# A change to a kernel

A Trainium2 kernel in raw Bass. Each change is traced through the code before it is run; then its result is given, and at the end why.

## The inputs

From the reference program:

~~~python
D_MODEL = 1024
BATCH = 1
SEQ = 1024
DEPTH = 1
HEAD_DIM = 64
CONV_WIDTH = D_MODEL // 2
CONV_K = 3
N_Q_HEADS = (D_MODEL // 2) // HEAD_DIM
N_KV_HEADS = 2
Q_PER_KV = N_Q_HEADS // N_KV_HEADS
ATTN_WIDTH = N_Q_HEADS * HEAD_DIM
KV_WIDTH = N_KV_HEADS * HEAD_DIM
MIX_WIDTH = CONV_WIDTH + ATTN_WIDTH
IN_WIDTH = 3 * CONV_WIDTH + ATTN_WIDTH + 2 * KV_WIDTH
WINDOW = 128
BLOCK = 128
N_BUCKETS = 32
MAX_DISTANCE = 128
N_EXPERTS = 32
TOP_K = 4
D_FF = D_MODEL
SWIGLU_LIMIT = 7.0
SWIGLU_ALPHA = 1.702
MOE_BLOCK = 128
EPS = 1e-5
kernel_name = "hymba_conv_swa_sink_t5_moe_block"
_drawn_inputs = setup_inputs
def setup_inputs(seed: int = 0) -> dict:
    key = jax.random.key(seed)
    ks = jax.random.split(key, 20)
    f32 = jnp.float32
    nrm = lambda k, shape, s: jax.random.normal(k, shape, f32) * s
    return {
        "x": nrm(ks[0], (BATCH, SEQ, D_MODEL), 1.0),
        "norm_mix": 1.0 + nrm(ks[1], (DEPTH, D_MODEL), 0.02),
        "w_in": nrm(ks[2], (DEPTH, D_MODEL, IN_WIDTH), D_MODEL ** -0.5),
        "b_in": nrm(ks[3], (DEPTH, IN_WIDTH), 0.02),
        "conv_w": nrm(ks[4], (DEPTH, CONV_K, CONV_WIDTH), CONV_K ** -0.5),
        "q_norm": 1.0 + nrm(ks[5], (DEPTH, HEAD_DIM), 0.02),
        "k_norm": 1.0 + nrm(ks[6], (DEPTH, HEAD_DIM), 0.02),
        "sinks": nrm(ks[7], (DEPTH, N_Q_HEADS), 1.0),
        "rel_bias": nrm(ks[8], (N_BUCKETS, N_Q_HEADS), 0.1),
        "out_norm_conv": 1.0 + nrm(ks[9], (DEPTH, CONV_WIDTH), 0.02),
        "out_norm_attn": 1.0 + nrm(ks[10], (DEPTH, ATTN_WIDTH), 0.02),
        "w_out": nrm(ks[11], (DEPTH, MIX_WIDTH, D_MODEL), MIX_WIDTH ** -0.5),
        "b_out": nrm(ks[12], (DEPTH, D_MODEL), 0.02),
        "norm_ffn": 1.0 + nrm(ks[13], (DEPTH, D_MODEL), 0.02),
        "w_router": nrm(ks[14], (DEPTH, D_MODEL, N_EXPERTS), D_MODEL ** -0.5),
        "b_router": nrm(ks[15], (DEPTH, N_EXPERTS), 0.01),
        "w1": nrm(ks[16], (DEPTH, N_EXPERTS, D_MODEL, 2 * D_FF), D_MODEL ** -0.5),
        "b1": nrm(ks[17], (DEPTH, N_EXPERTS, 2 * D_FF), 0.02),
        "w2": nrm(ks[18], (DEPTH, N_EXPERTS, D_FF, D_MODEL), D_FF ** -0.5),
        "b2": nrm(ks[19], (DEPTH, N_EXPERTS, D_MODEL), 0.02),
    }
def setup_inputs(seed=0):
    import zlib
    import numpy as np
    out = dict(_drawn_inputs(seed))
    spreads = {}
    factors = {'sinks': 5.325, 'b1': 6.852, 'b2': 7.921}
    for name, (base, spread) in spreads.items():
        noise = np.random.default_rng([zlib.crc32(name.encode()), seed]).standard_normal(out[name].shape)
        drawn = base * np.exp(spread * noise) if base else spread * noise
        out[name] = __import__('jax').numpy.asarray(drawn.astype(out[name].dtype))
    for name, factor in factors.items():
        out[name] = (out[name] * factor).astype(out[name].dtype)
    return out
~~~

## The kernel

This version passes the check below. Parts that the changes do not touch are left out, as marked.

~~~python
from contextlib import ExitStack
import numpy as np
import concourse.bass as bass
from concourse import mybir
ALU = mybir.AluOpType
ACT = mybir.ActivationFunctionType
F32 = mybir.dt.float32
BF16 = mybir.dt.bfloat16
I32 = mybir.dt.int32
U32 = mybir.dt.uint32
AX_X = mybir.AxisListType.X
P = 128
D = 1024
S = 1024
NB = S // P
KD = D // P
CW = 512
CC = CW // P
HD = 64
NH = 8
HALF = NH // 2
NKV = 2
AW = NH * HD
KVW = NKV * HD
# ... lines 25 to 28 left out
NE = 32
# ... lines 30 to 40 left out
PW = 256
# ... lines 42 to 46 left out
C_ID, C_TRI, C_IOTA, C_ONES, C_E, C_PART, C_TOK, C_HOT = 0, 128, 256, 512, 640, 672, 673, 721
# ... lines 48 to 74 left out
    def __init__(self, sem, unit=1, credit=0):
        self.sem, self.unit, self.credit = sem, unit, credit
# ... lines 77 to 79 left out
class Steps:
    def __init__(self, sem, per):
        self.sem, self.per, self.n = sem, per, 0
    def did(self, ins):
        ins.then_inc(self.sem, 1)
        self.n += 1
    def value(self, t):
        return t * self.per + self.n
# ... lines 88 to 91 left out
def head_of(s):
    return HALF * (s // HALF) + 2 * (s % 2) + s % HALF // 2
def mixer(nc, x_rows, out_rows, h2_rows, rel_rows, norm_mix, w_in, b_in, conv_w, q_norm, k_norm, sinks,
          rel_bias, out_norm_conv, out_norm_attn, w_out, b_out, norm_ffn, w_router, b_router, const,
          cst, tri_b, ones_b, picked, gates, before):
    ident = cst[:, C_ID:C_ID + P]
    with ExitStack() as ctx:
        def sb(name, shape, dt=F32):
            return ctx.enter_context(nc.sbuf_tensor(name, shape, dt))
        def ps(name, shape):
            return ctx.enter_context(nc.psum_tensor(name, shape, F32))
        all_sems = []
        def sem(name):
            all_sems.append(ctx.enter_context(nc.semaphore(name)))
            return all_sems[-1]
        credited = []
        def event(name, unit=1, credit=0):
            e = Event(sem(name), unit, credit)
            if credit:
                credited.append(e)
            return e
        w_in_sb = sb("w_in_sb", [P, KD, IN_W])
        w_out_sb = sb("w_out_sb", [P, KD, D])
        w_router_sb = sb("w_router_sb", [P, KD, NE])
        norm_ffn_row = sb("norm_ffn_row", [P, D])
# ... lines 117 to 121 left out
        attn_g_col = vectors[:, 36:40]
        q_norm_col = vectors[:, 40:41]
        k_norm_col = vectors[:, 41:42]
        b_qkv_row = sb("b_qkv_row", [P, AW + 2 * KVW])
        b_out_row = sb("b_out_row", [P, D])
        b_router_row = sb("b_router_row", [P, NE])
        q_scale_col = sb("q_scale_col", [P, 1])
        sink_row = sb("sink_row", [P, NH])
        rel_bias_sb = sb("rel_bias_sb", [NBUCKET, NH])
# ... lines 131 to 141 stand in the diff
        qk_sq = sb("qk_sq", [P, AW + KVW])
        qn = sb("qn", [P, AW])
        kn = sb("kn", [P, NKV, 2, HD])
        qT = sb("qT", [P, NH // 2, P])
        kT = sb("kT", [P, NKV, 2, P])
        v_keys = sb("v_keys", [P, 2, KVW])
        conv_u = sb("conv_u", [P, 2, P])
        conv_x = sb("conv_x", [P, CC, P + 2])
        conv_t = sb("conv_t", [P, 3, P])
        conv_y = sb("conv_y", [P, CC, P])
# ... lines 152 to 164 stand in the diff
        best_i = sb("best_i", [P, 8], U32)
        hot = sb("hot", [P, TOP_K, NE])
        hot_g = sb("hot_g", [P, TOP_K, NE])
        used = [0]
# ... lines 169 to 171 left out
        ss_x, ms_x, rstd_x = cols(1), cols(1), cols(1)
        ss_qk, ms_qk, rstd_qk = cols(NH + NKV), cols(NH + NKV), cols(NH + NKV)
        top, neg_top, sink_gap, sink_exp = cols(NH), cols(NH), cols(NH), cols(NH)
        row_sum, denom, rdenom = cols(NH), cols(NH), cols(NH)
        ss_ca, ms_ca, rstd_ca = cols(2), cols(2), cols(2)
        ss_f, ms_f, rstd_f = cols(1), cols(1), cols(1)
# ... lines 178 to 181 left out
        conv_ss = sb("conv_ss", [P, P])
        ps_q = ps("ps_q", [P, 512])
        ps_kv = ps("ps_kv", [P, 512])
        ps_c = ps("ps_c", [P, 2, 512])
        ps_s = ps("ps_s", [P, 2048])
# ... lines 187 to 192 stand in the diff
        qkv_w_loaded = [sem(f"qkv_w_loaded{i}") for i in range(2)]
        conv_w_loaded = [sem(f"conv_w_loaded{c}") for c in range(CC)]
        out_w_loaded = sem("out_w_loaded")
        cleared = sem("buffers_cleared")
# ... lines 197 to 207 left out
        x_squared = event("x_squared")
# ... lines 209 to 216 left out
        v_ready = event("v_ready")
# ... lines 218 to 222 left out
        conv_done = [event(f"conv_done{c}") for c in range(CC)]
        u_ready = [event(f"u_ready{c}") for c in range(CC)]
        conv_out = [event(f"conv_out{c}", 1, 1) for c in range(CC)]
        conv_squared = event("conv_squared")
        conv_scaled = event("conv_scaled")
        conv_summed = event("conv_summed")
        qk_turned = event("qk_turned")
        k_shifted = event("k_shifted")
        qT_ready = event("qT_ready")
        scored = [event(f"scored_{i}") for i in ("first", "second")]
# ... lines 233 to 246 stand in the diff
        res_loaded = event("res_loaded", 16)
        res_biased = event("res_biased")
        conv_mixed = event("conv_mixed")
        attn_mixed = event("attn_mixed")
        x1_ready = event("x1_ready", 1, 1)
        x1_squared = event("x1_squared")
# ... lines 253 to 258 left out
        parts_read = event("parts_read")
        conv_joined = event("conv_joined")
        routed = event("routed")
        logits_read = event("logits_read", 1, 1)
# ... lines 263 to 269 stand in the diff
        ctx.callback(clear_sems, nc, all_sems)
        block = ctx.enter_context(nc.Block())
        early = [
            (rel_const, const[:, C_HOT:C_W]),
            (rel_bias_sb[:], rel_bias),
            (sink_row[:], sinks[0].partition_broadcast(P)),
            (cst[:], const[:, 0:C_HOT]),
            (vector_rows[0:8, :], norm_mix.rearrange("o (k p) -> (o k) p", p=P)),
# ... lines 278 to 284 stand in the diff
            (vector_rows[41:42, HD:P], k_norm),
        ]
        late = [
            (b_out_row[:], b_out[0].partition_broadcast(P)),
# ... lines 289 to 293 left out
        def wait(eng, e, t):
            eng.wait_ge(e.sem, e.of(t))
        @block.sync
        def _(sp):
            w_rows = w_in[0].rearrange("(k p) n -> p k n", p=P)
            sp.dma_start(x_in[:], x_rows[0:P, :]).then_inc(x_loaded.sem, 16)
            for dst, src in early:
                sp.dma_start(dst, src).then_inc(early_loaded, 16)
            for i in range(2):
                part = slice(i * KD // 2, (i + 1) * KD // 2)
                sp.dma_start(w_in_sb[:, part, QKV0:IN_W], w_rows[:, part, QKV0:IN_W]).then_inc(qkv_w_loaded[i], 16)
            sp.dma_start(b_qkv_row[:], b_in[0, QKV0:IN_W].partition_broadcast(P)).then_inc(qkv_b_loaded, 16)
            sp.wait_ge(rel_made, 1)
            sp.dma_start(rel_rows, rel_row).then_inc(rel_stored, 16)
            def load_conv_w(c):
                for j in range(3):
                    first = j * CW + c * P
                    sp.dma_start(w_in_sb[:, :, first:first + P], w_rows[:, :, first:first + P]).then_inc(conv_w_loaded[c], 16)
            load_conv_w(0)
            sp.wait_ge(rel_stored, 16)
            slanted = bass.AP(tensor=rel_rows.tensor, offset=0, ap=[[1, P], [REL_W, NH], [1, 2 * P]])
            sp.dma_start(probs[:], slanted).then_inc(bias_loaded, 16)
            for c in range(1, CC):
# ... lines 317 to 323 stand in the diff
            def load_residual(t):
                wait(sp, x1_ready, t - 1)
                sp.dma_start(x_res[:], x_rows[bass.ds(t * P, P), :]).then_inc(res_loaded.sem, 16)
            with sp.Fori(0, NB - 1) as t:
# ... lines 328 to 331 left out
        def _(pool):
# ... lines 333 to 336 left out
            nc.gpsimd.memset(v_keys[:], 0.0).then_inc(cleared, 1)
# ... lines 338 to 341 left out
            def rsqrt(mean, t, src, dst, done):
                wait(pool, mean, t)
                nc.gpsimd.tensor_tensor(dst, src, minus_half[:, 0:src.shape[1]], ALU.pow).then_inc(done.sem, 1)
# ... lines 345 to 348 left out
            def add_taps_pool(t, c):
# ... lines 350 to 354 left out
                pool.wait_ge(pstep.sem, pstep.value(t))
                pstep.did(nc.gpsimd.tensor_tensor(conv_t[:, 1, :], conv_t[:, 2, :], conv_t[:, 1, :], ALU.add))
                pool.wait_ge(pstep.sem, pstep.value(t))
                nc.gpsimd.tensor_tensor(conv_t[:, 2, :], conv_t[:, 1, :], conv_t[:, 0, :], ALU.add).then_inc(tapped[c].sem, 1)
            def one_block(t, more, first=False):
# ... lines 360 to 362 left out
                if first:
                    wait(pool, biased[1], t)
                    nc.gpsimd.tensor_tensor(bias_all[:, :, 0:P], bias_prev[:],
                                            cst[:, C_ONES:C_ONES + P].unsqueeze(1).broadcast_to([P, NH, P]),
                                            ALU.mult).then_inc(bias_switched, 1)
                add_taps_pool(t, 3)
                for i in range(CC):
                    wait(pool, conv_out[i], t)
                wait(pool, conv_mixed, t - 1)
                nc.gpsimd.tensor_tensor(conv_s[:], conv_y[:], conv_g_col.unsqueeze(2).broadcast_to([P, CC, P]),
# ... lines 373 to 384 left out
                one_block(t, True)
            one_block(NB - 1, False)
        @block.scalar
# ... lines 388 to 394 stand in the diff
                wait(act, qk_ready, n)
                nc.scalar.activation(qk_sq[:], qk[:], ACT.Square).then_inc(qk_squared.sem, 1)
            def add_u_bias(t, c):
                wait(act, conv_done[c], t)
                if c < 2:
                    wait(act, conv_out[c + 2], t - 1)
                else:
# ... lines 402 to 407 stand in the diff
            square_qk(0)
            act.wait_ge(scale_made, 1)
# ... lines 410 to 416 stand in the diff
                nc.scalar.activation(kT[:, :, 1, :], ps_s[:, 512:512 + 2 * P].rearrange("p (v k) -> p v k", v=2),
# ... lines 418 to 439 stand in the diff
                for i in range(2):
                    wait(act, h2_turned[i], t)
                    nc.scalar.copy(h2T[:, 4 * i:4 * i + 4, :], ps_s[:, 512 * i:512 * i + 512].rearrange(
# ... lines 443 to 448 left out
                nc.scalar.activation(exp4, best[:, 0:TOP_K], ACT.Exp, bias=neg_best,
                                     accum_out=sum4).then_inc(best_exped.sem, 1)
# ... lines 451 to 455 left out
        def _(dve):
            def mean(ss, ms, width):
                return nc.vector.tensor_scalar(ms, ss, 1.0 / width, EPS, ALU.mult, ALU.add)
            def x_to_mean(n):
                wait(dve, x_squared, n)
                mean(ss_x, ms_x, D).then_inc(x_mean.sem, 1)
            def read_hT(n, i):
                wait(dve, x_turned[i], n)
                nc.vector.tensor_tensor(hT[:, 4 * i:4 * i + 4, :],
                                        ps_c[:, i, :].rearrange("p (k q) -> p k q", k=4),
                                        norm_mix_col[:, 4 * i:4 * i + 4].unsqueeze(2).broadcast_to([P, 4, P]),
                                        ALU.mult).then_inc(hT_ready[i].sem, 1)
            def read_qkv(n):
# ... lines 469 to 473 left out
                nc.vector.tensor_copy(v_keys[:, 0, :], v_keys[:, 1, :]).then_inc(v_shifted.sem, 1)
                wait(dve, v_shifted, n)
                nc.vector.tensor_tensor(v_keys[:, 1, :], ps_kv[:, KVW:2 * KVW], b_qkv_row[:, AW + KVW:],
                                        ALU.add).then_inc(v_ready.sem, 1)
            def norm_qk(n):
# ... lines 479 to 482 left out
                mean(ss_qk, ms_qk, HD).then_inc(qk_mean.sem, 1)
# ... lines 484 to 492 left out
            def gate_input(t, c):
                wait(dve, conv_done[c], t)
                wait(dve, u_ready[c], t)
                nc.vector.scalar_tensor_tensor(out=conv_x[:, c, 2:], in0=ps_c[:, c % 2, P:2 * P],
                                               scalar=b_in_col[:, CC + c:CC + c + 1], in1=conv_u[:, c % 2, :],
                                               op0=ALU.add, op1=ALU.mult).then_inc(gated[c].sem, 1)
            def add_taps(t, c):
                wait(dve, gated[c], t)
                then_wait(t, nc.vector.tensor_scalar(conv_t[:, 0, :], conv_x[:, c, 2:], conv_w_col[:, 2, c:c + 1],
                                                     None, ALU.mult))
                then_wait(t, nc.vector.scalar_tensor_tensor(
                    out=conv_t[:, 1, :], in0=conv_x[:, c, 1:P + 1], scalar=conv_w_col[:, 1, c:c + 1],
                    in1=conv_t[:, 0, :], op0=ALU.mult, op1=ALU.add))
                nc.vector.scalar_tensor_tensor(
                    out=conv_t[:, 2, :], in0=conv_x[:, c, 0:P], scalar=conv_w_col[:, 0, c:c + 1],
                    in1=conv_t[:, 1, :], op0=ALU.mult, op1=ALU.add).then_inc(tapped[c].sem, 1)
            def gate_output(t, c):
                wait(dve, tapped[c], t)
                nc.vector.scalar_tensor_tensor(out=conv_y[:, c, :], in0=ps_c[:, c % 2, 0:P], scalar=b_in_col[:, c:c + 1],
                                               in1=conv_t[:, 2, :], op0=ALU.add, op1=ALU.mult).then_inc(conv_out[c].sem, 1)
            def then_wait(t, ins):
                vstep.did(ins)
                dve.wait_ge(vstep.sem, vstep.value(t))
            def add_bias(t, i):
                part = slice(i * HALF, (i + 1) * HALF)
                nc.vector.tensor_tensor(probs[:, part, :], ps_heads[:, part, :], bias_all[:, part, :],
                                        ALU.add).then_inc(biased[i].sem, 1)
            def find_top(t, i):
                part = slice(i * HALF, (i + 1) * HALF)
                then_wait(t, nc.vector.tensor_tensor(top[:, part], denom[:, part], sink_slots[:, part], ALU.max))
# ... lines 523 to 528 stand in the diff
            nc.vector.tensor_copy(sink_slots[:].rearrange("p (g b a) -> p g b a", g=2, b=2),
                                  sink_row[:].rearrange("p (g a b) -> p g b a", g=2, b=2)).then_inc(slots_made, 1)
            nc.vector.tensor_copy(rel_bias_slots[:].rearrange("p (g b a) -> p g b a", g=2, b=2),
                                  rel_bias_sb[:].rearrange("p (g a b) -> p g b a", g=2, b=2)).then_inc(slots_made, 1)
            dve.wait_ge(rel_summed, 1)
            nc.vector.tensor_tensor(rel_row, ps_s[0:NH, 0:REL_W], rel_const[0:NH, REL_W:2 * REL_W],
                                    ALU.add).then_inc(rel_made, 1)
            dve.wait_ge(vectors_turned, 1)
            nc.vector.tensor_copy(vectors[:], ps_s[:, 512:554]).then_inc(vectors_ready, 1)
# ... lines 538 to 544 left out
            nc.vector.tensor_copy(bias_prev[:], ps_heads[:, :, 0:P]).then_inc(bias_flipped, 1)
            nc.vector.tensor_copy(bias_all[:, :, P:2 * P], ps_heads[:, :, P:2 * P]).then_inc(bias_flipped, 1)
            dve.wait_ge(bias_flipped, 2)
            nc.vector.tensor_copy(tri_b[:], cst[:, C_TRI:C_TRI + P])
            nc.vector.tensor_copy(ones_b[:], cst[:, C_ONES:C_ONES + P])
# ... lines 550 to 605 stand in the diff
                wait(dve, conv_mixed, t)
# ... lines 607 to 612 stand in the diff
                wait(dve, attn_mixed, t)
                nc.vector.scalar_tensor_tensor(out=x1[:], in0=ps_s[:, D:2 * D], scalar=rstd_ca[:, 1:2],
                                               in1=x1[:], op0=ALU.mult, op1=ALU.add).then_inc(x1_ready.sem, 1)
                if more:
                    read_hT(t + 1, 1)
                wait(dve, x1_squared, t)
                mean(ss_f, ms_f, D).then_inc(f_mean.sem, 1)
                wait(dve, f_rstd, t)
                nc.vector.scalar_tensor_tensor(out=h2[:], in0=x1[:], scalar=rstd_f, in1=norm_ffn_row[:],
# ... lines 622 to 633 left out
                then_wait(t, nc.vector.tensor_tensor(
                    hot[:], cst[:, C_E:C_E + NE].unsqueeze(1).broadcast_to([P, TOP_K, NE]),
                    best_f[:, 0:TOP_K].unsqueeze(2).broadcast_to([P, TOP_K, NE]), ALU.is_equal))
                then_wait(t, nc.vector.tensor_reduce(picked[:, bass.ds(t, 1), :].rearrange("p o e -> p (o e)"),
                                                     hot[:].rearrange("p k e -> p e k"), AX_X, ALU.max))
# ... lines 639 to 642 left out
                then_wait(t, nc.vector.reciprocal(rsum4, sum4))
                then_wait(t, nc.vector.tensor_scalar(gate4, exp4, rsum4, None, ALU.mult))
                then_wait(t, nc.vector.tensor_tensor(hot_g[:], hot[:], gate4.unsqueeze(2).broadcast_to([P, TOP_K, NE]),
# ... lines 646 to 654 left out
        def _(pe):
            def turn_x(n, i):
                for k in range(4 * i, 4 * i + 4):
                    last = pe.transpose(ps_c[:, i, (k % 4) * P:(k % 4 + 1) * P], xn[:, k * P:(k + 1) * P], ident)
                last.then_inc(x_turned[i].sem, 1)
            def project_q(n):
                for k in range(KD):
# ... lines 662 to 664 left out
                    pe.matmul(ps_q[:], hT[:, k, :], w_in_sb[:, k, QKV0:QKV0 + AW], start=(k == 0), stop=(k == KD - 1))
            def project_kv(n, ks=range(KD)):
                for k in ks:
                    last = pe.matmul(ps_kv[:, 0:2 * KVW], hT[:, k, :], w_in_sb[:, k, QKV0 + AW:IN_W],
# ... lines 669 to 671 left out
            def route_quarters(t):
                for r in range(2):
                    wait(pe, h2T_ready[r], t)
                    for g in range(4):
                        k = 4 * r + g
                        last = pe.matmul(ps_parts[g * NE:(g + 1) * NE, :], w_router_sb[:, k, :], h2T[:, k, :],
                                         start=(r == 0), stop=(r == 1), tile_position=(0, g * NE))
                last.then_inc(parts_routed.sem, 1)
            def project_conv(t, c, parts=range(3)):
                pe.wait_ge(conv_w_loaded[c], 48)
                for j in parts:
                    for k in range(KD):
                        first = j * CW + c * P
                        last = pe.matmul(ps_c[:, c % 2, j * P:(j + 1) * P], w_in_sb[:, k, first:first + P],
# ... lines 686 to 706 stand in the diff
                      start=True, stop=True).then_inc(rel_summed, 1)
            pe.transpose(ps_s[:, 512:554], vector_rows, ident[0:42, 0:42]).then_inc(vectors_turned, 1)
            wait(pe, x_normed, 0)
# ... lines 710 to 715 left out
            for i in range(4):
                last = pe.matmul(ps_s[:, i * 512:(i + 1) * 512], rel_const[:, 2 * REL_W:], probs[:, 2 * i:2 * i + 2, :].rearrange(
                    "p h k -> p (h k)"), start=True, stop=True)
# ... lines 719 to 725 stand in the diff
                    pe.transpose(ps_s[:, i * P:(i + 1) * P], qn[:, i * P:(i + 1) * P], ident)
                for i in range(NKV):
# ... lines 728 to 735 stand in the diff
                    h = head_of(s)
                    a = HD * (h % 2)
                    last = pe.matmul(ps_heads[:, s, :], qT[a:a + HD, h // 2, :],
                                     kT[a:a + HD, h // (NH // NKV), :, :].rearrange("p j k -> p (j k)"),
# ... lines 740 to 781 stand in the diff
                    project_q(t + 1)
                wait(pe, h2_ready, t)
                for i in range(2):
                    for k in range(4 * i, 4 * i + 4):
                        last = pe.transpose(ps_s[:, k * P:(k + 1) * P], h2[:, k * P:(k + 1) * P], ident)
# ... lines 787 to 794 left out
                last = pe.matmul(ps_route, route_parts[:], cst[:, C_STACK:C_STACK + NE], start=True, stop=True)
# ... lines 796 to 799 left out
def experts(nc, h2_rows, out_rows, w1, b1, w2, b2, cst, tri_b, ones_b, picked, gates, before):
    ident = cst[:, C_ID:C_ID + P]
    ones = cst[:, C_ONES:C_ONES + P]
# ... lines 803 to 806 left out
    with ExitStack() as ctx:
        def sb(name, shape, dt=F32):
            return ctx.enter_context(nc.sbuf_tensor(name, shape, dt))
        def ps(name, shape):
            return ctx.enter_context(nc.psum_tensor(name, shape, F32))
        def sem(name):
            return ctx.enter_context(nc.semaphore(name))
        credited = []
        def event(name, unit=1, credit=0):
            e = Event(sem(name), unit, credit)
            if credit:
                credited.append(e)
            return e
        def wait(eng, e, t):
            eng.wait_ge(e.sem, e.of(t))
# ... lines 822 to 867 left out
        earlier = sb("earlier", [P, P])
        order = sb("order", [P, P], BF16)
        ends = sb("ends", [1, len(SIZES)], I32)
        ended, started, first, held, size, past = (sb(n, [P, 1]) for n in ("ended", "started", "first", "held", "size", "past"))
# ... lines 872 to 889 left out
        rstep = Steps(sem("routing_step"), 0)
# ... lines 891 to 955 left out
        def _(sp):
            def load_pieces(i, e):
                w, first = (w1, 2 * i * PW) if 2 * i < P1 else (w2, (2 * i - P1) * PW)
                src = w[0, e, :, first:first + 2 * PW].rearrange("o (k p) f -> p (o k) f", p=P)
                sp.dma_start(w_slot[:, i, :, :], src).then_inc(w_loaded[i].sem, 16)
            sp.wait_ge(pool_moved.sem, 32)
            sp.wait_ge(rows_moved.sem, 16)
            wide, narrow_jobs = job_counts(sp)
            with sp.If(wide > 0):
                with sp.Fori(0, wide) as q:
                    e = expert_of(sp, q)
                    for i in range(LOADS):
                        wait(sp, w_used[i], q - 1)
                        load_pieces(i, bass.ds(e, 1))
            with sp.If(narrow_jobs > 0):
                with sp.Fori(0, narrow_jobs) as t:
                    q = t + wide
                    e = expert_of(sp, q)
                    for i in range(LOADS):
                        wait(sp, w_used[i], q - 1)
                        load_pieces(i, bass.ds(e, 1))
                        if i == W1_LOADS - 1:
                            wait(sp, hid_read[W1_LOADS - 1], t - 1)
                            src = b1[0, bass.ds(e, 1), :].rearrange("o f -> (o f)")
                            sp.dma_start(b1_row[:], src.partition_broadcast(P)).then_inc(b1_loaded.sem, 16)
                    wait(sp, out_read[1], t - 1)
                    src = b2[0, bass.ds(e, 1), :].rearrange("o f -> (o f)")
                    sp.dma_start(b2_row[:], src.partition_broadcast(P)).then_inc(b2_loaded.sem, 16)
        @block.gpsimd
        def _(pool):
            pool.dma_start(y_rows[0:NE, 0, :], b1[0, :, 0:D]).then_inc(pool_moved.sem, 16)
            pool.dma_start(y_rows[0:NE, 1, :], b1[0, :, D:2 * D]).then_inc(rows_moved.sem, 16)
# ... lines 988 to 1006 left out
            def get(done, i, n):
                nc.gpsimd.indirect_dma_start(
                    out=x_got[0:n, i, :], out_offset=None, in_=h2_rows,
                    in_offset=bass.IndirectOffsetOnAxis(ap=idx_next[0:n, i:i + 1], axis=0)).then_inc(done.sem, 16)
# ... lines 1011 to 1052 left out
        def _(act):
            nc.scalar.copy(iota_b[:], cst[:, C_IOTA:C_IOTA + CAP]).then_inc(counters_copied, 1)
            nc.scalar.copy(entry[:, :, 0], cst[:, C_TOK:C_TOK + NB]).then_inc(counters_copied, 1)
            nc.scalar.copy(entry[:, :, 1], cst[:, C_TOK + NB:C_TOK + 2 * NB]).then_inc(counters_copied, 1)
            for bank in ps_flat:
                nc.scalar.activation(bank, cst[:, 0:2 * CAP], ACT.Copy, scale=0.0).then_inc(units_cleared, 1)
            act.wait_ge(biases_read, 3)
            def wide_job(q):
# ... lines 1061 to 1068 left out
                for p in range(P1, PIECES):
                    wait(act, unit_done[p], q)
                    for u in range(2):
                        m = 2 * (p - P1) + u
                        last = nc.scalar.activation(yT[:, m, :], ps_unit[p % RING][:, u, :], ACT.Identity,
                                                    bias=b2_cur[:, m:m + 1])
# ... lines 1075 to 1092 left out
        def _(dve):
            v = nc.vector
            def then_wait(ins):
                rstep.did(ins)
                dve.wait_ge(rstep.sem, rstep.n)
# ... lines 1098 to 1105 left out
            def read_list(t):
# ... lines 1107 to 1112 left out
                v.tensor_reduce(gate_next[:], list_sb[:, :, 2:5], AX_X, ALU.add).then_inc(gate_summed.sem, 1)
            then_wait(v.scalar_tensor_tensor(out=token[:], in0=cst[:, C_TOK:C_TOK + NB], scalar=32.0,
# ... lines 1115 to 1123 left out
            then_wait(v.tensor_scalar(limits[:, 0, :], cst[:, C_IOTA:C_IOTA + last_size], float(SIZE_STEP), float(SIZES[0]),
                                      ALU.mult, ALU.add))
            then_wait(v.tensor_scalar(marks[:], cst[:, C_IOTA:C_IOTA + len(SIZES)], float(P),
# ... lines 1127 to 1140 left out
            then_wait(v.tensor_scalar(first[:], started[:], job, -float(CAP), ALU.subtract, ALU.mult))
            then_wait(v.scalar_tensor_tensor(out=junk_e[:, 2, :], in0=cst[:, C_E:C_E + NE], scalar=ended[:], in1=counts[:],
                                             op0=ALU.is_equal, op1=ALU.mult, accum_out=held[:]))
            then_wait(v.tensor_scalar(past[:], ended[:], NE - 0.5, 4096.0, ALU.is_gt, ALU.mult))
            then_wait(v.scalar_tensor_tensor(out=limits[:, 1, :], in0=limits[:, 0, :], scalar=first[:],
                                             in1=held[:].broadcast_to([P, last_size]), op0=ALU.add, op1=ALU.is_lt,
                                             accum_out=size[:]))
# ... lines 1148 to 1153 left out
            v.tensor_copy(fields[:, 2:3], first[:]).then_inc(fields_cast, 1)
            then_wait(v.tensor_tensor(other[:], counts[:].unsqueeze(1).broadcast_to([P, NB, NE]), rank[:], ALU.subtract))
            then_wait(v.tensor_tensor(other[:], other[:], token[:].unsqueeze(2).broadcast_to([P, NB, NE]), ALU.add))
# ... lines 1157 to 1162 left out
            v.tensor_scalar(order[:], cst[:, C_IOTA:C_IOTA + P], order_rank[:], None, ALU.is_equal).then_inc(order_ready, 1)
# ... lines 1164 to 1203 left out
            turned = ps_flat[0].rearrange("p (j u e) -> p j u e", u=2, e=NE)
            b1_units = b1T[:].rearrange("p (j u) e -> p j u e", u=2)
            v.tensor_copy(b1_units[:, :, 0, :], turned[:, :, 0, :]).then_inc(biases_read, 1)
            v.tensor_scalar(b1_units[:, :, 1, :], turned[:, :, 1, :], 1.0, None, ALU.add).then_inc(biases_read, 1)
# ... lines 1208 to 1244 left out
            def read_narrow_list(t):
# ... lines 1246 to 1250 left out
                v.tensor_reduce(gate_next[:, 0:1], list_sb[:, 0, 2:5], AX_X, ALU.add).then_inc(gate_summed.sem, 1)
# ... lines 1252 to 1313 left out
        def _(pe):
# ... lines 1315 to 1330 left out
            def piece(q, p, n):
# ... lines 1332 to 1335 left out
                first = p % 2 * PW
# ... lines 1337 to 1401 left out
            def biases():
                pe.wait_ge(pool_moved.sem, 32)
                pe.wait_ge(rows_moved.sem, 16)
                for m in range(2 * P1):
                    first = (m // 2) * PW + m % 2
# ... lines 1407 to 1443 left out
def program(nc, x, norm_mix, w_in, b_in, conv_w, q_norm, k_norm, sinks, rel_bias, out_norm_conv,
# ... lines 1445 to 1449 left out
    with ExitStack() as ctx:
        cst = ctx.enter_context(nc.sbuf_tensor("cst", [P, C_HOT], F32))
# ... lines 1452 to 1455 left out
        before = ctx.enter_context(nc.sbuf_tensor("before", [P, NB + 1, NE], BF16))
# ... lines 1457 to 1480 left out
~~~

## The check

Each version is built for the chip and then run in the instruction-level simulator with its race detector on. The run must end, and the outputs must be finite and agree with the reference within bounds. A version can fail by a data race, a semaphore race, a deadlock, NaN or inf, wrong values, a read of memory that it has not written, or a refusal by the build. The simulator fills memory that was never written with NaN and refuses most reads of bytes that still belong to an earlier tile.

## Change 1, to the kernel above

~~~diff
--- before.py
+++ after.py
@@ -131,11 +131,9 @@
         rel_bias_slots = sb("rel_bias_slots", [NBUCKET, NH])
         sink_slots = sb("sink_slots", [P, NH])
         minus_half = sb("minus_half", [P, NH + NKV])
-        bias_prev = sb("bias_prev", [P, NH, P])
         bias_all = sb("bias_all", [P, NH, 2 * P])
         x_in = sb("x_in", [P, D])
         x_res = sb("x_res", [P, D])
-        junk = sb("junk", [P, D])
         xn = sb("xn", [P, D])
         hT = sb("hT", [P, KD, P])
         qk = sb("qk", [P, AW + KVW])
@@ -152,13 +150,16 @@
         conv_sq = sb("conv_sq", [P, CC, P])
         conv_s = sb("conv_s", [P, CC, P])
         probs = sb("probs", [P, NH, 2 * P])
-        pT = sb("pT", [P, 2, 2 * P])
-        attn = sb("attn", [P, AW])
+        pT = sb("pT", [P, 2, 2, HALF * P])
+        diag = sb("diag", [P, NH, P])
+        attn_ss = sb("attn_ss", [P, P])
         attnT = sb("attnT", [P, CC, P])
         x1 = sb("x1", [P, D])
         h2 = sb("h2", [P, D])
         h2T = sb("h2T", [P, KD, P])
         small = sb("small", [P, 160])
+        bias_prev = h2[:].rearrange("p (h q) -> p h q", h=NH)
+        attn_sq = qk_sq[:, 0:AW].rearrange("p (c q) -> p c q", c=CC)
         rel_const = x1[:, 0:2 * REL_W + P]
         vector_rows = h2[0:42, 0:P]
         rel_row = h2T[:].rearrange("p k q -> p (k q)")[0:NH, 0:REL_W]
@@ -187,6 +188,7 @@
         ps_heads = ps_s[:].rearrange("p (h k) -> p h k", h=NH)
         ps_route = ps_s[:, 1024:1024 + NE]
         ps_parts = ps_s[:, 1536:1536 + P]
+        ps_turned = [[ps_q[:], ps_kv[:]], [ps_s[:, 1024:1536], ps_s[:, 1536:2048]]]
         early_loaded = sem("early_loaded")
         late_loaded = sem("late_loaded")
         qkv_b_loaded = sem("qkv_b_loaded")
@@ -233,14 +235,14 @@
         biased = [event(f"biased_{i}") for i in ("first", "second")]
         bias_switched = sem("bias_switched")
         neg_ready = [event(f"neg_ready_{i}") for i in ("first", "second")]
-        exped = [event(f"exped{h}") for h in range(NH)]
-        sink_exped = event("sink_exped")
-        p_turned = [event(f"p_turned{h}") for h in range(NH)]
-        pT_ready = [event(f"pT_ready{h}") for h in range(NH)]
-        av_done = [event(f"av_done{h}", 1, 1) for h in range(NH)]
-        attn_ready = event("attn_ready")
+        exped = [event(f"exped_{i}") for i in ("first", "second")]
+        diag_ready = [event(f"diag_ready_{i}") for i in ("first", "second")]
+        p_turned = [[event(f"p_turned_{i}{j}") for j in range(2)] for i in ("first", "second")]
+        pT_ready = [[event(f"pT_ready_{i}{j}") for j in range(2)] for i in ("first", "second")]
+        av_done = event("av_done")
         attn_squared = event("attn_squared")
-        attn_turned = event("attn_turned")
+        attn_joined = event("attn_joined")
+        attn_summed = event("attn_summed")
         attnT_ready = event("attnT_ready")
         ca_mean = event("conv_attn_mean")
         ca_rstd = event("conv_attn_rstd")
@@ -263,7 +265,7 @@
         stored = event("rows_stored", 32, 1)
         best_ready = event("best_ready")
         best_exped = event("best_exped")
-        vstep = Steps(sem("vector_step"), 21)
+        vstep = Steps(sem("vector_step"), 23)
         pstep = Steps(sem("pool_step"), 8)
         gated = [event(f"gated{c}") for c in range(CC)]
         tapped = [event(f"tapped{c}") for c in range(CC)]
@@ -278,7 +280,8 @@
             (vector_rows[8:20, :], b_in[:, 0:QKV0].rearrange("o (k p) -> (o k) p", p=P)),
             (vector_rows[20:32, :], conv_w.rearrange("o j (c p) -> (o j c) p", p=P)),
             (vector_rows[32:36, :], out_norm_conv.rearrange("o (k p) -> (o k) p", p=P)),
-            (vector_rows[36:40, :], out_norm_attn.rearrange("o (k p) -> (o k) p", p=P)),
+            (vector_rows[36:40, 0:HD], out_norm_attn[:, 0:AW // 2].rearrange("o (h d) -> (o h) d", d=HD)),
+            (vector_rows[36:40, HD:P], out_norm_attn[:, AW // 2:AW].rearrange("o (h d) -> (o h) d", d=HD)),
             (vector_rows[40:41, 0:HD], q_norm),
             (vector_rows[40:41, HD:P], q_norm),
             (vector_rows[41:42, 0:HD], k_norm),
@@ -317,7 +320,11 @@
                 load_conv_w(c)
             for dst, src in late:
                 sp.dma_start(dst, src).then_inc(late_loaded, 16)
-            sp.dma_start(w_out_sb[:], w_out[0].rearrange("(k p) n -> p k n", p=P)).then_inc(out_w_loaded, 16)
+            sp.dma_start(w_out_sb[:, 0:CC, :], w_out[0, 0:CW, :].rearrange("(k p) n -> p k n", p=P)).then_inc(out_w_loaded, 16)
+            for i in range(2):
+                first = CW + i * AW // 2
+                sp.dma_start(w_out_sb[i * HD:(i + 1) * HD, CC:, :],
+                             w_out[0, first:first + AW // 2, :].rearrange("(h d) n -> d h n", d=HD)).then_inc(out_w_loaded, 16)
             def load_block(n, rows):
                 wait(sp, x_normed, n)
                 sp.dma_start(x_in[:], rows).then_inc(x_loaded.sem, 16)
@@ -388,7 +395,7 @@
         def _(act):
             def prepare(n):
                 wait(act, x_loaded, n)
-                nc.scalar.activation(junk[:], x_in[:], ACT.Square, accum_out=ss_x).then_inc(x_squared.sem, 1)
+                nc.scalar.activation(xn[:], x_in[:], ACT.Square, accum_out=ss_x).then_inc(x_squared.sem, 1)
                 wait(act, x_rstd, n)
                 nc.scalar.activation(xn[:], x_in[:], ACT.Copy, scale=rstd_x).then_inc(x_normed.sem, 1)
             def square_qk(n):
@@ -402,6 +409,14 @@
                     wait(act, conv_out[c - 2], t)
                 nc.scalar.activation(conv_u[:, c % 2, :], ps_c[:, c % 2, 2 * P:3 * P], ACT.Identity,
                                      bias=b_in_col[:, 2 * CC + c:2 * CC + c + 1]).then_inc(u_ready[c].sem, 1)
+            def exp_half(t, i):
+                wait(act, neg_ready[i], t)
+                for h in range(HALF):
+                    s = HALF * i + h
+                    nc.scalar.activation(probs[:, s, :], probs[:, s, :], ACT.Exp, bias=neg_top[:, s:s + 1],
+                                         accum_out=row_sum[:, s:s + 1])
+                part = slice(i * HALF, (i + 1) * HALF)
+                nc.scalar.activation(sink_exp[:, part], sink_gap[:, part], ACT.Exp).then_inc(exped[i].sem, 1)
             prepare(0)
             act.wait_ge(vectors_ready, 1)
             nc.scalar.activation(q_scale_col[:], q_norm_col, ACT.Copy, scale=HD ** -0.5).then_inc(scale_made, 1)
@@ -410,7 +425,6 @@
             act.wait_ge(cleared, 6)
             def one_block(t, more):
                 add_u_bias(t, 0)
-                add_u_bias(t, 1)
                 wait(act, qk_turned, t)
                 nc.scalar.copy(kT[:, :, 0, :], kT[:, :, 1, :]).then_inc(k_shifted.sem, 1)
                 wait(act, k_shifted, t)
@@ -418,22 +432,20 @@
                                      ACT.Copy, scale=k_norm_col)
                 nc.scalar.activation(qT[:].rearrange("p h q -> p (h q)"), ps_s[:, 0:512],
                                      ACT.Copy, scale=q_scale_col[:]).then_inc(qT_ready.sem, 1)
+                add_u_bias(t, 1)
+                exp_half(t, 0)
                 add_u_bias(t, 2)
-                for s in range(NH):
-                    if s % HALF == 0:
-                        wait(act, neg_ready[s // HALF], t)
-                    nc.scalar.activation(probs[:, s, :], probs[:, s, :], ACT.Exp, bias=neg_top[:, s:s + 1],
-                                         accum_out=row_sum[:, s:s + 1]).then_inc(exped[s].sem, 1)
+                exp_half(t, 1)
                 add_u_bias(t, 3)
-                nc.scalar.activation(sink_exp, sink_gap, ACT.Exp).then_inc(sink_exped.sem, 1)
                 wait(act, conv_out[3], t)
                 nc.scalar.activation(conv_sq[:], conv_y[:], ACT.Square).then_inc(conv_squared.sem, 1)
                 if more:
                     prepare(t + 1)
-                wait(act, attn_ready, t)
-                nc.scalar.activation(junk[:, 0:AW], attn[:], ACT.Square, accum_out=ss_ca[:, 1:2]).then_inc(attn_squared.sem, 1)
+                wait(act, av_done, t)
+                nc.scalar.activation(qk_sq[:, 0:AW], ps_c[:, 0, :],
+                                     ACT.Square).then_inc(attn_squared.sem, 1)
                 wait(act, x1_ready, t)
-                nc.scalar.activation(junk[:], x1[:], ACT.Square, accum_out=ss_f).then_inc(x1_squared.sem, 1)
+                nc.scalar.activation(h2[:], x1[:], ACT.Square, accum_out=ss_f).then_inc(x1_squared.sem, 1)
                 act.dma_start(out_rows[bass.ds(t * P, P), :], x1[:]).then_inc(stored.sem, 16)
                 wait(act, h2_ready, t)
                 act.dma_start(h2_rows[bass.ds(t * P, P), :], h2[:]).then_inc(stored.sem, 16)
@@ -523,6 +535,17 @@
                 nc.vector.tensor_tensor(sink_gap[:, part], sink_slots[:, part], top[:, part], ALU.subtract)
                 nc.vector.tensor_scalar(neg_top[:, part], top[:, part], -1.0, None,
                                         ALU.mult).then_inc(neg_ready[i].sem, 1)
+            def normalise(t, i):
+                part = slice(i * HALF, (i + 1) * HALF)
+                wait(dve, exped[i], t)
+                then_wait(t, nc.vector.tensor_tensor(denom[:, part], row_sum[:, part], sink_exp[:, part], ALU.add))
+                then_wait(t, nc.vector.reciprocal(rdenom[:, part], denom[:, part]))
+                nc.vector.tensor_tensor(diag[:, part, :], ident.unsqueeze(1).broadcast_to([P, HALF, P]),
+                                        rdenom[:, part].unsqueeze(2).broadcast_to([P, HALF, P]),
+                                        ALU.mult).then_inc(diag_ready[i].sem, 1)
+            def read_turned(t, i, j):
+                wait(dve, p_turned[i][j], t)
+                nc.vector.tensor_copy(pT[:, i, j, :], ps_turned[i][j]).then_inc(pT_ready[i][j].sem, 1)
             dve.wait_ge(cleared, 6)
             x_to_mean(0)
             dve.wait_ge(early_loaded, all_early)
@@ -550,56 +573,50 @@
             def one_block(t, more, first=False):
                 vstep.n = 0
                 then_wait(t, nc.vector.tensor_copy(conv_x[:, :, 0:2], conv_x[:, :, P:P + 2]))
-                for c in range(2):
-                    gate_input(t, c)
-                    add_taps(t, c)
-                    gate_output(t, c)
-                gate_input(t, 2)
+                gate_input(t, 0)
+                add_taps(t, 0)
+                gate_output(t, 0)
+                gate_input(t, 1)
                 wait(dve, scored[0], t)
                 if not first:
                     dve.wait_ge(bias_switched, 1)
-                wait(dve, av_done[NH - 1], t - 1)
                 add_bias(t, 0)
                 wait(dve, biased[0], t)
                 then_wait(t, nc.vector.tensor_reduce(denom[:, 0:HALF], probs[:, 0:HALF, :], AX_X, ALU.max))
                 wait(dve, scored[1], t)
                 add_bias(t, 1)
                 find_top(t, 0)
+                add_taps(t, 1)
+                gate_output(t, 1)
                 wait(dve, biased[1], t)
                 then_wait(t, nc.vector.tensor_reduce(denom[:, HALF:NH], probs[:, HALF:NH, :], AX_X, ALU.max))
                 find_top(t, 1)
+                normalise(t, 0)
+                gate_input(t, 2)
+                normalise(t, 1)
                 gate_output(t, 2)
-                for s in range(NH):
-                    wait(dve, p_turned[s], t)
-                    if s >= 2:
-                        wait(dve, av_done[s - 2], t)
-                    nc.vector.tensor_copy(pT[:, s % 2, :], (ps_q, ps_kv)[s % 2][:, 0:2 * P]).then_inc(pT_ready[s].sem, 1)
-                    if s == 2:
-                        gate_input(t, 3)
-                    elif s == 6:
-                        gate_output(t, 3)
-                wait(dve, sink_exped, t)
-                then_wait(t, nc.vector.tensor_tensor(denom, row_sum, sink_exp, ALU.add))
-                then_wait(t, nc.vector.reciprocal(rdenom.rearrange("p (g a b) -> p g b a", g=2, b=2),
-                                                   denom.rearrange("p (g b a) -> p g b a", g=2, b=2)))
+                gate_input(t, 3)
+                read_turned(t, 0, 0)
+                read_turned(t, 0, 1)
+                gate_output(t, 3)
+                read_turned(t, 1, 0)
+                read_turned(t, 1, 1)
                 if more:
                     x_to_mean(t + 1)
                 wait(dve, conv_squared, t)
                 nc.vector.tensor_reduce(conv_ss[:], conv_sq[:].rearrange("p c q -> p q c"), AX_X,
                                         ALU.add).then_inc(conv_joined.sem, 1)
-                wait(dve, av_done[NH - 1], t)
-                nc.vector.tensor_tensor(attn[:].rearrange("p (h d) -> p h d", d=HD),
-                                        ps_c[:, 0, :].rearrange("p (h d) -> p h d", d=HD),
-                                        rdenom.unsqueeze(2).broadcast_to([P, NH, HD]), ALU.mult).then_inc(attn_ready.sem, 1)
+                wait(dve, av_done, t)
+                nc.vector.tensor_tensor(attnT[:].rearrange("p (a b) q -> p a b q", b=2),
+                                        ps_c[:, 0, :].rearrange("p (a b q) -> p a b q", b=2, q=P),
+                                        attn_g_col.rearrange("p (b a) -> p a b", a=2).unsqueeze(3).broadcast_to([P, 2, 2, P]),
+                                        ALU.mult).then_inc(attnT_ready.sem, 1)
+                wait(dve, attn_squared, t)
+                nc.vector.tensor_reduce(attn_ss[:], attn_sq.rearrange("p c q -> p q c"), AX_X,
+                                        ALU.add).then_inc(attn_joined.sem, 1)
+                wait(dve, attn_summed, t)
                 wait(dve, conv_summed, t)
-                nc.vector.tensor_copy(ss_ca[:, 0:1], ps_kv[:, 2 * P:2 * P + 1]).then_inc(vstep.sem, 1)
-                vstep.n += 1
-                wait(dve, attn_turned, t)
-                nc.vector.tensor_tensor(attnT[:], ps_c[:, 1, :].rearrange("p (c q) -> p c q", c=CC),
-                                        attn_g_col.unsqueeze(2).broadcast_to([P, CC, P]),
-                                        ALU.mult).then_inc(attnT_ready.sem, 1)
-                dve.wait_ge(vstep.sem, vstep.value(t))
-                wait(dve, attn_squared, t)
+                then_wait(t, nc.vector.tensor_copy(ss_ca, ps_kv[:, 2 * P:2 * P + 2]))
                 mean(ss_ca, ms_ca, CW).then_inc(ca_mean.sem, 1)
                 if more:
                     read_hT(t + 1, 0)
@@ -607,6 +624,8 @@
                 wait(dve, ca_rstd, t)
                 wait(dve, res_biased, t)
                 wait(dve, stored, t - 1)
+                if first:
+                    dve.wait_ge(bias_switched, 1)
                 dve.wait_ge(late_loaded, all_late)
                 then_wait(t, nc.vector.scalar_tensor_tensor(out=x1[:], in0=ps_s[:, 0:D], scalar=rstd_ca[:, 0:1],
                                                             in1=x_res[:], op0=ALU.mult, op1=ALU.add))
@@ -686,21 +705,28 @@
                                          hT[:, k, :], start=(k == 0), stop=(k == KD - 1))
                 if parts[-1] == 2:
                     last.then_inc(conv_done[c].sem, 1)
-            def turn_p(t, s):
-                wait(pe, exped[s], t)
-                if s >= 2:
-                    wait(pe, pT_ready[s - 2], t)
+            def turn_p(t, i):
+                wait(pe, diag_ready[i], t)
                 for j in range(2):
-                    last = pe.transpose((ps_q, ps_kv)[s % 2][:, j * P:(j + 1) * P], probs[:, s, j * P:(j + 1) * P], ident)
-                last.then_inc(p_turned[s].sem, 1)
-            def attend(t, s):
-                h = head_of(s)
-                kv = h // (NH // NKV)
-                wait(pe, pT_ready[s], t)
+                    for h in range(HALF):
+                        s = HALF * i + h
+                        last = pe.matmul(ps_turned[i][j][:, h * P:(h + 1) * P], probs[:, s, j * P:(j + 1) * P], diag[:, s, :],
+                                         start=True, stop=True)
+                    last.then_inc(p_turned[i][j].sem, 1)
+            def attend(t):
+                wait(pe, v_ready, t)
+                wait(pe, conv_out[2], t)
                 for j in range(2):
-                    last = pe.matmul(ps_c[:, 0, h * HD:(h + 1) * HD], pT[:, s % 2, j * P:(j + 1) * P],
-                                     v_keys[:, j, kv * HD:(kv + 1) * HD], start=(j == 0), stop=(j == 1))
-                last.then_inc(av_done[s].sem, 1)
+                    for i in range(2):
+                        wait(pe, pT_ready[i][j], t)
+                    for i in range(2):
+                        last = pe.matmul(ps_c[i * HD:(i + 1) * HD, 0, :], v_keys[:, j, i * HD:(i + 1) * HD], pT[:, i, j, :],
+                                         start=(j == 0), stop=(j == 1), tile_position=(0, i * HD))
+                last.then_inc(av_done.sem, 1)
+            def sum_squares(t, joined, ss, i, done):
+                wait(pe, joined, t)
+                pe.matmul(ps_kv[:, 2 * P + i:2 * P + i + 1], ss[:], cst[:, C_ONES:C_ONES + 1],
+                          start=True, stop=True).then_inc(done.sem, 1)
             pe.wait_ge(early_loaded, all_early)
             pe.wait_ge(slots_made, 2)
             pe.matmul(ps_s[0:NH, 0:REL_W], rel_bias_slots[:], rel_const[0:NBUCKET, 0:REL_W],
@@ -719,7 +745,7 @@
             last.then_inc(bias_turned, 1)
             def one_block(t, more):
                 project_conv(t, 0)
-                project_conv(t, 1)
+                project_conv(t, 1, (0,))
                 wait(pe, qk_normed, t)
                 pe.wait_ge(bias_flipped, 2)
                 for i in range(NH // 2):
@@ -728,8 +754,7 @@
                     last = pe.transpose(ps_s[:, 512 + i * P:512 + (i + 1) * P],
                                         kn[:, i, :, :].rearrange("p j d -> p (j d)"), ident)
                 last.then_inc(qk_turned.sem, 1)
-                wait(pe, conv_out[0], t)
-                project_conv(t, 2)
+                project_conv(t, 1, (1, 2))
                 wait(pe, qT_ready, t)
                 wait(pe, logits_read, t - 1)
                 for s in (0, 2, 1, 3, 4, 6, 5, 7):
@@ -740,42 +765,33 @@
                                      start=True, stop=True)
                     if s % HALF == HALF - 1:
                         last.then_inc(scored[s // HALF].sem, 1)
+                wait(pe, conv_out[0], t)
+                project_conv(t, 2)
                 wait(pe, conv_out[1], t)
-                project_conv(t, 3, (0, 1))
-                turn_p(t, 0)
-                project_conv(t, 3, (2,))
-                for s in range(NH):
-                    if s + 1 < NH:
-                        turn_p(t, s + 1)
-                    if s == 0:
-                        wait(pe, conv_out[2], t)
-                        wait(pe, v_ready, t)
-                    attend(t, s)
+                project_conv(t, 3)
+                for i in range(2):
+                    turn_p(t, i)
+                attend(t)
                 wait(pe, conv_scaled, t)
                 wait(pe, biased[1], t)
-                pe.wait_ge(out_w_loaded, 16)
+                pe.wait_ge(out_w_loaded, 48)
                 for n in range(2):
                     for k in range(CC):
                         last = pe.matmul(ps_s[:, n * 512:(n + 1) * 512], conv_s[:, k, :],
                                          w_out_sb[:, k, n * 512:(n + 1) * 512], start=(k == 0), stop=(k == CC - 1))
                     if n == 0:
-                        wait(pe, conv_joined, t)
-                        pe.matmul(ps_kv[:, 2 * P:2 * P + 1], conv_ss[:], cst[:, C_ONES:C_ONES + 1],
-                                  start=True, stop=True).then_inc(conv_summed.sem, 1)
-                        wait(pe, attn_ready, t)
-                        wait(pe, conv_out[3], t)
-                        for c in range(CC):
-                            turned = pe.transpose(ps_c[:, 1, c * P:(c + 1) * P], attn[:, c * P:(c + 1) * P], ident)
-                        turned.then_inc(attn_turned.sem, 1)
+                        sum_squares(t, conv_joined, conv_ss, 0, conv_summed)
                 last.then_inc(conv_mixed.sem, 1)
+                sum_squares(t, attn_joined, attn_ss, 1, attn_summed)
+                wait(pe, attnT_ready, t)
                 if more:
                     wait(pe, x_normed, t + 1)
+                    wait(pe, conv_out[3], t)
                     turn_x(t + 1, 0)
-                wait(pe, attnT_ready, t)
                 for n in range(2):
                     for k in range(CC):
                         last = pe.matmul(ps_s[:, D + n * 512:D + (n + 1) * 512], attnT[:, k, :],
-                                         w_out_sb[:, CC + k, n * 512:(n + 1) * 512], start=(k == 0), stop=(k == CC - 1))
+                                         w_out_sb[:, CC + head_of(k), n * 512:(n + 1) * 512], start=(k == 0), stop=(k == CC - 1))
                 last.then_inc(attn_mixed.sem, 1)
                 if more:
                     turn_x(t + 1, 1)
~~~

### Trace

1. The diff, in order.
   - Buffers: `bias_prev` becomes a view of `h2`. `junk` and `attn` go. `pT` grows to [P,2,2,512]. `diag` and `attn_ss` arrive. `attn_sq` is a view of `qk_sq`.
   - PSUM: `ps_turned` names ps_q, ps_kv and banks 2 and 3 of ps_s.
   - Events are per half, `av_done` loses its credit, and `vstep` goes from 21 to 23.
   - DMA: the attention gains load in two pieces and w_out in three (wait 48).
   - ACT: squares land in xn, qk_sq and h2; `exp_half` is new.
   - DVE: `normalise`, `read_turned`, a new order, attnT straight from ps_c bank 0.
   - PE: `turn_p` multiplies by diag, `attend` makes a transposed output, `sum_squares` uses ps_kv columns 256 and 257.

2. Space. Removed: 4096 + 4096 + 2048 + 2048 = 12288 B. Added: 8192 + 4096 + 512 = 12800 B. Net growth is 512 B. The visible mixer tensors and cst come to about 208 KB, near 212992 B, but several declarations are left out, so the total cannot be formed. Nothing printed shows an overflow.

3. Does the slot order survive? `head_of` gives slots 0..3 heads 0,2,1,3 and slots 4..7 heads 4,6,5,7, so half i is exactly kv head i. `turn_p` yields probs^T · diag = [key, query] scaled by 1/denom of that query. `attend` puts half i at partitions 64i..64i+63, with columns slot·128+q. For slot k = 2a+b the head is 2b+a. The gain index `"p (b a) -> p a b"` is 2b+a, and the gain rows hold head h beside head 4+h. w_out row group `CC + head_of(k)` holds features 512 + 256i + 64h + d at partition 64i+d. All three agree.

4. Accumulation in `attend`: j=0 starts, j=1 adds, with i interleaved in one bank. i=0 writes quadrants 0 and 1, i=1 quadrants 2 and 3. The Trainium skill's PSUM page says a start clears only the quadrants written, so neither half loses its bits. `route_quarters` uses the same shape of loop.

5. vstep count. Gone: denom, reciprocal, and the explicit ss_ca step. New: four in two `normalise` calls, and one ss_ca `then_wait`. Net +2, and 21+2 = 23.

6. Does xn survive the square into it? `prepare(t+1)` runs after `wait(act, conv_out[3], t)`, which needs project_conv(t,3), queued on PE behind turn_x(t,1). The readers of the old xn are done. The second write waits x_rstd, which follows x_squared.

7. h2 as bias_prev and as scratch. vector_rows is read by the PE transpose before `dve.wait_ge(vectors_turned, 1)`, and bias_prev is written after that. Pool reads bias_prev before bias_switched. In block 0 DVE waits `bias_switched` before x1, and ACT writes h2 only after x1_ready. In block t, `wait(dve, stored, t - 1)` covers the earlier h2 store and h2_turned the PE reads. Closed.

8. qk_sq: ACT overwrites it after av_done, behind qk_normed. DVE reads attn_sq before attn_joined, and ACT next passes x1_ready, which follows attn_summed. The next square_qk is on an unprinted line; the printed part of the block up to h2_turned does not contain it.

9. The removed `wait(dve, av_done[NH - 1], t - 1)`: add_bias(t) overwrites probs, last read by turn_p(t-1). scored[0] at t is signalled by a later PE matmul, and the PE page says matmuls complete in program order. The same chain protects pT and diag. No remaining wait uses av_done at t-1, so the lost credit is harmless.

10. ps_turned banks. ps_q and ps_kv are last read by DVE in read_qkv, ahead of diag_ready in DVE's FIFO. Banks 2 and 3 hold scores 4..7, read before biased[1], then neg_ready[1], exped[1], diag_ready[1]. sum_squares writes ps_kv after conv_joined, which DVE issues after read_turned(0,1). The ss_ca copy waits both sums, and project_kv(t+1) needs hT_ready, issued later on DVE. Fine.

11. conv_t is shared by DVE and Pool. gate_input(2) stands after gate_output(1) and gate_input(3) after gate_output(2), so Pool never overwrites taps in use. conv_u: add_u_bias(2) waits conv_out[0]. Holds.

12. Deadlock, first block. DVE gate_input(1) needs u_ready[1]: ACT reaches it after qT_ready, and PE issues qk_turned and then conv 1 parts (1,2). normalise(0) needs exped[0], after find_top(0). gate_input(2) needs conv_done[2], which needs conv_out[0]. exped[1] follows add_u_bias(2). conv_done[3] needs conv_out[1], issued before normalise. attn_summed needs attn_joined, from av_done and attn_squared; ACT gets there after x_rstd, whose x_mean DVE issues before waiting av_done. No cycle; blocks 3 and 7 repeat it, the last without the turn_x part.

13. ps_c bank 0 after attend: `nc.scalar.activation(qk_sq[:, 0:AW], ps_c[:, 0, :]` and the DVE attnT product both wait only for av_done. Are they ordered? No line orders them. Both are reads, so no bytes can go stale by memory order, but the Trainium skill's PSUM page says ACT and DVE reads of one bank and quadrant at once collide on silicon. Whether the check counts two reads is not settled by its wording. ACT usually reaches its read after conv_sq and prepare(t+1), but that is timing. Against PE's later turn_x(t+1,0), attnT_ready and attn_joined cover both reads. This place stays open.

14. Operands: the attnT product has three free dimensions; diag takes broadcast SBUF inputs; the two-column copy reads written PSUM only. Each new tensor is written before its first read.

15. Forecast: values, waits and counts hold. The riskiest access is the ACT square beside the DVE read of ps_c bank 0. It is closed as a memory race because neither writes that bank and PE waits for both, and it stays possible as a bank conflict. A pass is more likely, with B the main alternative.

Verdict before the run: it passes the check (chance of passing: 64 in 100).

### Result

The version failed with a data race.

~~~text
PsumBankConflict: PSUM bank conflict (core 0): Activation READ(ps_c) and the earlier DVE READ(ps_c) both use PSUM bank 2, partitions 0-31, and nothing orders them: the earlier instruction is DVE instruction #58 and engine Activation is only synchronized with DVE instructions through #56.
Prior Instruction I-508 : DVE TensorTensor wait:S[av_done]>=1 out=[dt.float32@attnT_set:[[512, 128], [1, 512]]] in=[dt.float32@ps_c_set:[[1024, 128], [1, 512]], dt.float32@vectors_set+36:[[42, 128], [1, 2], [2, 2], [0, 128]]] op=AluOpType.mult  update:S[attnT_ready]++1
Current Instruction I-321 : ACT Activation wait:S[av_done]>=R[Activation_tmp_279] out=[dt.float32@qk_sq_set:[[640, 128], [1, 512]]] in=[dt.float32@ps_c_set:[[1024, 128], [1, 512]], 0, 1, 0] func=ActivationFunctionType.Square  update:S[attn_squared]++1
~~~

## Trying a fix

Step 13 found it: both reads of `ps_c[:, 0, :]` wait only for `av_done`. The message names Activation I-321 and DVE I-508, instruction #58, on PSUM bank 2, partitions 0-31; Activation is synchronized only through #56. Waiting for `attnT_ready` orders the square behind the product.

~~~diff
--- before.py
+++ after.py
@@ -442,5 +442,5 @@
                 if more:
                     prepare(t + 1)
-                wait(act, av_done, t)
+                wait(act, attnT_ready, t)
                 nc.scalar.activation(qk_sq[:, 0:AW], ps_c[:, 0, :],
                                      ACT.Square).then_inc(attn_squared.sem, 1)
~~~

`attnT_ready` is raised by the DVE product, which itself follows `av_done`, so PE write, DVE read and ACT square form one chain. DVE waits for `attn_squared` only after the product, and its earlier `conv_squared` and `x_squared` come from ACT instructions before the new wait, so no cycle forms. No count or buffer changes. Other printed PSUM handovers look ordered; a fault in later or unprinted code is the main remaining risk. Chance of passing: 83 in 100.

The patched version passed the check.

The pass confirms that ordering the two reads was enough: with the square behind the product the check raises nothing further, though the patched version was not run on a chip. The patch cures the fault. It gives up only the overlap of the ACT square with the DVE product. Moving `wait(dve, attn_squared, t)` in front of the product would order the pair the other way round; no run tested that.

## Why change 1 failed

The rule that decides is in the Trainium skill's PSUM page: two engines may not use one bank and quadrant at the same time, and two reads count. The page measures such a pair on a chip as an error with wrong data when the streams overlap; whether they overlap in this kernel was not run. Before the change DVE alone read that bank into `attn`, and ACT squared `attn` from SBUF after `attn_ready`.

The trace in hindsight. Step 13 found the exact pair and stated "No line orders them", then left it open, saying that counting two reads "is not settled by its wording". The PSUM page that the step cites includes reads against reads, and the result shows that the check counts them too. Step 15 kept the conflict as "possible" yet forecast a pass.

The printed waits bear out that nothing orders the pair: in the blocks with `more`, of ACT's waits before the square the one that reaches furthest into DVE's work, through Pool, is `x_rstd`, and DVE issues that `x_to_mean` before the attnT product.

Step 8 leaves the next `square_qk` unplaced, though it could have followed `wait(act, qk_ready, n)` in it.

To carry over. When a change makes a second engine read a PSUM bank directly, check that a wait, or a chain of waits, puts one reader behind the other; a shared wait on the producer does not order them, and the check refuses two unordered reads of one bank and quadrant.
